# A change to a kernel

A Trainium2 kernel in Tile. Each change is traced through the code before it is run; then its result is given, and at the end why.

## The inputs

From the reference program:

~~~python
D_MODEL = 1024
BATCH = 1
SEQ = 1024
DEPTH = 2
DEC_BATCH = 8
DEC_SEQ = 1
PAST_LEN = 8192
PAGE_SIZE = 128
N_META = 16
N_MIXERS = 2
N_SSD_LAYERS = (DEPTH + 1) // 2
N_LRU_LAYERS = DEPTH // 2
CONV_WIDTH = 4
EPS = 1e-6
SSD_EXPAND = 2
D_INNER = SSD_EXPAND * D_MODEL
SSD_HEAD_DIM = 64
SSD_HEADS = D_INNER // SSD_HEAD_DIM
SSD_GROUPS = 8
SSD_HPG = SSD_HEADS // SSD_GROUPS
SSD_STATE = 128
SSD_CHUNK = 128
SSD_CONV_DIM = D_INNER + 2 * SSD_GROUPS * SSD_STATE
SSD_IN_DIM = D_INNER + SSD_CONV_DIM + SSD_HEADS
D_RNN = D_MODEL
LRU_BLOCKS = 8
LRU_BLOCK_W = D_RNN // LRU_BLOCKS
LRU_C = 8.0
D_FF = 4 * D_MODEL
kernel_name = "hybrid_ssd_rglru_decode_step"
~~~

The reference program's inputs, by name, type and shape:

~~~text
x_prompt: float32 [1, 1024, 1024]
x_sample: float32 [8, 1, 1024]
state_ssd_conv: float32 [1, 8, 3, 4096]
state_ssd_h: float32 [1, 8, 32, 64, 128]
state_lru_conv: float32 [1, 8, 3, 1024]
state_lru_h: float32 [1, 8, 1024]
meta_tokens: float32 [16, 1024]
norm_mix_pre: float32 [2, 1024]
norm_mix_post: float32 [2, 1024]
norm_ffn_pre: float32 [2, 1024]
norm_ffn_post: float32 [2, 1024]
ssd_w_in: float32 [1, 1024, 6176]
ssd_conv_w: float32 [1, 4, 4096]
ssd_conv_b: float32 [1, 4096]
ssd_dt_bias: float32 [1, 32]
ssd_a_log: float32 [1, 32]
ssd_d: float32 [1, 32]
ssd_norm: float32 [1, 2048]
ssd_w_out: float32 [1, 2048, 1024]
lru_w_in: float32 [1, 1024, 2048]
lru_b_in: float32 [1, 2048]
lru_conv_w: float32 [1, 4, 1024]
lru_conv_b: float32 [1, 1024]
lru_w_a: float32 [1, 8, 128, 128]
lru_b_a: float32 [1, 1024]
lru_w_x: float32 [1, 8, 128, 128]
lru_b_x: float32 [1, 1024]
lru_lambda: float32 [1, 1024]
lru_w_out: float32 [1, 1024, 1024]
lru_b_out: float32 [1, 1024]
ffn_w1: float32 [2, 1024, 4096]
ffn_w2: float32 [2, 4096, 1024]
~~~

## The kernel

This version passes the check below. Parts that the changes do not touch are left out, as marked.

~~~python
# ... lines 1 to 4 stand in the diff
from concourse import mybir
from concourse._compat import with_exitstack
from concourse.masks import make_identity
F32 = mybir.dt.float32
F16 = mybir.dt.float16
I32 = mybir.dt.int32
AF = mybir.ActivationFunctionType
OP = mybir.AluOpType
AX = mybir.AxisListType
PSUM = bass.MemoryType.PSUM
DRAM = bass.MemoryType.DRAM
RED = bass.bass_isa.ReduceOp
EXPSET = "natural_log_exp_and_others"
P = 128
# ... lines 19 to 24 left out
CW = 350
NV = 1048
WC = (350, 350, 348)
E = 1072
G = 8
# ... lines 30 to 38 left out
def offsets(parts):
    off, o = {}, 0
    for n, w in parts:
        off[n] = (o, w)
        o += w
    return off, o
def cols(c):
    return slice(c * CW, c * CW + WC[c])
class Carve:
    def __init__(self, tiles):
        self.free = [[t, 0] for t in tiles]
    def tile(self, shape, dt, name=None):
        n = 1
        for x in shape[1:]:
            n *= x
        for f in self.free:
            t, o = f
            if o + n <= t.shape[-1]:
                f[1] = o + n
# ... lines 58 to 96 stand in the diff
        for lane in list(self.lanes):
            if next(lane, self) is self:
                self.lanes.remove(lane)
    def drain(self):
# ... lines 101 to 117 stand in the diff
        self.tiny = ctx.enter_context(tc.tile_pool(name="tiny", bufs=3))
        self.upool = ctx.enter_context(tc.tile_pool(name="u", bufs=1))
        self.ws = ctx.enter_context(tc.tile_pool(name="ws", bufs=2))
        self.wh = ctx.enter_context(tc.tile_pool(name="wh", bufs=5))
        self.dram = ctx.enter_context(tc.tile_pool(name="dram", bufs=1, space=DRAM))
        self.psp = ctx.enter_context(tc.tile_pool(name="ps", bufs=1, space=PSUM))
        c = self.const
        self.table(EXPSET)
        self.ysctx = ExitStack()
        self.yspool = self.ysctx.enter_context(tc.tile_pool(name="yspool", bufs=1))
        self.v = {}
        for pool, parts, name in ((c, SMALL, "small"), (self.yspool, SSMALL, "ssmall")):
            off, n = offsets(parts)
            t = pool.tile([P, n], F32, name=name)
# ... lines 132 to 138 stand in the diff
                                base=0, channel_multiplier=-1)
        self.ones = c.tile([P, P], F32, name="ones")
        nc.vector.memset(self.ones, 1.0)
        self.eps = c.tile([P, 1], F32, name="eps")
        nc.vector.memset(self.eps, EPS)
        gm = c.tile([P, 5], F32, name="gm")
        for i in range(4):
            nc.vector.tensor_reduce(gm[:, i:i + 1], self.v["gpre"][:, 8 * i:8 * i + 8], axis=AX.X, op=OP.max,
                                    apply_absolute_value=True)
# ... lines 148 to 167 left out
        self.xd = [[self.dram.tile([P, KT * w], F32, name=f"xd{i}{c}") for c, w in enumerate(WC)] for i in range(3)]
        self.yd = [self.dram.tile([P, 4 * NV], F16, name=f"yd{i}") for i in range(G)]
        self.csd = self.dram.tile([288, P], F32, name="csd")
        self.bcd = [self.dram.tile([8, 2, P], F32, name=f"bcd{i}") for i in range(2)]
        self.mad = [self.dram.tile([P, KT * w], F32, name=f"mad{c}") for c, w in enumerate(WC)]
# ... lines 173 to 181 left out
        for l in range(2):
            for b in range(4):
                sp += [(a["w1"][l, 4 * b + s], "H" if b else "h") for s in range(4)]
                for s in range(4):
                    if (l, b) == (0, 2):
                        sp.append((a["w_lru_in"][4 + s], "g"))
                    sp.append((a["w2"][l, 4 * b + s], "S" if b < 3 else "2"))
# ... lines 189 to 192 left out
        self.ready = []
# ... lines 194 to 197 left out
        self.lanes.append(self.wl)
# ... lines 199 to 202 left out
    def pow2(self, b, n, pool, tag):
# ... lines 204 to 207 left out
        nc.vector.tensor_scalar(p.bitcast(I32), q.bitcast(I32), EXPMASK, None, op0=OP.bitwise_and)
        s = pool.tile([P, n], F32, tag="s" + tag, name="s" + tag)
        nc.vector.tensor_scalar(s.bitcast(I32), p.bitcast(I32), -1.0, POW2SUM, op0=OP.mult, op1=OP.add)
# ... lines 211 to 223 left out
    def split(self, w, st, s, parts):
        nc = self.nc
        n = st.shape[-1]
        step = n // parts
        for i in range(parts):
            sl = slice(i * step, (i + 1) * step)
            nc.scalar.activation(w[:, 0, sl], st[:, sl], AF.Copy, scale=s[:, i:i + 1])
            yield
            h = step // 2
            for o in (i * step, i * step + h):
                nc.vector.scalar_tensor_tensor(w[:, 1, o:o + h], st[:, o:o + h], s[:, i:i + 1], w[:, 0, o:o + h],
                                               op0=OP.mult, op1=OP.subtract)
    def wconv(self, st, kind, cols=SW):
        nc, ty = self.nc, self.tiny
        w = self.wh.tile([P, 2, KT * cols], F16, tag="wh", name="wh") if kind != "g" else None
        if kind in "HS":
            npair = 4 if kind == "H" else NSUM
            wp = self.wh.tile([P, 2, KT * cols], F16, tag="wh", name="wp")[:, :, :3 * npair * P]
# ... lines 242 to 244 left out
        if kind == "a":
            nc.scalar.activation(w[:, 0], st, AF.Abs, accum_out=rm)
        elif kind in "dhH":
            nc.vector.tensor_reduce(rm, st, axis=AX.X, op=OP.max, apply_absolute_value=True)
        elif kind == "g":
# ... lines 250 to 272 left out
        if kind in "HS":
            s, inv = self.quarter(s, inv)
        if kind in "2S":
# ... lines 276 to 278 left out
        if kind in "HS":
# ... lines 280 to 282 left out
        if kind in "HS":
            w = (w, wp)
        self.ready.append((w, inv, self.hidden_scale(gb, inv) if kind in "hH" else None))
# ... lines 286 to 292 left out
    def sums(self, wp, st, s, npair, parts):
# ... lines 294 to 297 left out
        for ks, sk in groups:
            for o, a in ((0, q(0, 0, ks)), (1, q(0, 1, ks)), (2, q(1, 1, ks))):
                hi, lo = wp[:, 0, o, ks], wp[:, 1, o, ks]
# ... lines 301 to 305 left out
        tt = nc.gpsimd.tensor_tensor
# ... lines 307 to 312 left out
    def product(self, ps, i, w, B, T, npair):
# ... lines 314 to 322 left out
        ops = [(lq(l, k), rq(r, k)) for k in range(npair) for l, r in ((0, 0), (0, 1), (1, 0))]
# ... lines 324 to 329 left out
    def chain(self, ps, ops):
# ... lines 331 to 333 left out
        def load(src, kind, cols=SW):
# ... lines 335 to 388 left out
    def new_u(self):
        U = self.upool.tile([P, 3, KT, 2, CW], F16, tag="u", name="U")
# ... lines 391 to 400 left out
        self.tab(r, r, AF.Exp, scale=-0.5)
# ... lines 402 to 425 left out
    def boundary(self, m, ss, xc, piece, ipost, xdst, ipre, U, pool):
        nc = self.nc
        c, lo, hi = piece
        n = hi - lo
        gp = self.v["gpost"][:, 8 * ipost:8 * ipost + 8]
        yield
        r = self.rstd(ss, D, pool, n)
        yield
        if ipre is None:
            dst = xdst.rearrange("p (k c) -> p k c", k=KT)[:, :, lo:hi]
            nv = KT if hi < WC[c] else 6
            for k in range(KT):
                if k >= nv:
                    nc.scalar.activation(m[:, k], m[:, k], AF.Copy, scale=gp[:, k:k + 1])
                    nc.gpsimd.tensor_tensor(m[:, k], m[:, k], r, op=OP.mult)
                    nc.gpsimd.tensor_tensor(xc[:, k], xc[:, k], m[:, k], op=OP.add)
                else:
                    nc.vector.scalar_tensor_tensor(m[:, k], m[:, k], gp[:, k:k + 1], r, op0=OP.mult, op1=OP.mult)
                    nc.vector.tensor_tensor(xc[:, k], xc[:, k], m[:, k], op=OP.add)
                if k % 2:
                    nc.sync.dma_start(dst[:, k - 1:k + 1], xc[:, k - 1:k + 1])
                if k == 3:
                    yield
            return
        ss2 = pool.tile([P, CW], F32, tag="ss", name="ss", bufs=2)[:, :n]
        for k in range(KT):
            nc.vector.scalar_tensor_tensor(m[:, k], m[:, k], gp[:, k:k + 1], r, op0=OP.mult, op1=OP.mult)
            nc.vector.tensor_tensor(xc[:, k], xc[:, k], m[:, k], op=OP.add)
            self.add_square(ss2, xc[:, k], k == 0, pool)
            if k == 3:
                yield
        nc.gpsimd.dma_start(xdst.rearrange("p (k c) -> p k c", k=KT), xc)
        yield
        yield
        yield
        yield from self.normed([xc[:, k] for k in range(KT)], ss2, ipre, U[:, c, :, 0, :n], U[:, c, :, 1, :n], pool)
        self.udone.add(c)
    def last_phase(self, ws, act, ipost, xsrc, xdst, ipre, evac, pre=None, split0=None):
        nc = self.nc
        pool = self.bnd
        U = self.new_u()
        self.ahead = 1
        self.udone = set()
        pieces = [(c, 0, WC[c]) for c in range(3)]
        if ipre is None:
            pieces[2:] = [(2, 0, 224), (2, 224, WC[2])]
        for piece in pieces:
            c, lo, hi = piece
            n = hi - lo
            if c == 2:
                self.ahead = 2
            if lo:
# ... lines 478 to 480 left out
                xc = pool.tile([P, KT, CW], F32, tag="xc", name="xc")[:, :, :n]
            nc.sync.dma_start(xc, xsrc[c].rearrange("p (k c) -> p k c", k=KT)[:, :, lo:hi])
            ss = pool.tile([P, CW], F32, tag="ss", name="ss", bufs=2)[:, :n]
            m = self.u_rows(U, c)[:, :, lo:hi]
            if pre is not None:
                pre(c, m)
            part = lambda k, c: tuple(z[:, lo:hi] for z in act(k, c))
            pss = {}
            if c == 0 and split0:
                for mm in range(KT):
                    pss[mm] = self.mm()
                    self.bundle(pss[mm][:, :n], ws[mm // 2][0], mm % 2, part, c, kts=range(split0), last=False)
                    self.tick()
            for mm in range(KT):
                w, inv = ws[mm // 2]
                if mm in pss:
                    ps = pss[mm]
                    self.bundle(ps[:, :n], w, mm % 2, part, c, kts=range(split0, KT), first=False)
# ... lines 499 to 504 left out
            self.lanes.append(self.boundary(m, ss, xc, piece, ipost, xdst[c], ipre, U, pool))
    def open_bnd(self):
        self.bndctx = ExitStack()
        self.bnd = self.bndctx.enter_context(self.tc.tile_pool(name="bnd", bufs=1, side="right", reuse_waits="tile"))
    def first_phase(self, strips, act, evac):
        for cc in ((0, 1), (2,)):
            for c in cc:
                while c not in self.udone:
# ... lines 513 to 515 left out
            for s, w in enumerate(strips):
# ... lines 517 to 523 left out
    def ssd(self):
# ... lines 525 to 527 left out
        U = self.upool.tile([P, 2, KT, NV], F16, tag="u", name="U")
        self.uact = lambda k, c: (U[:, 0, k, cols(c)], U[:, 1, k, cols(c)])
        with tc.tile_pool(name="dts", bufs=1) as dts:
            with tc.tile_pool(name="rows", bufs=1, reuse_waits="tile") as rows, \
                    tc.tile_pool(name="tmp", bufs=1, reuse_waits="tile") as tmp:
# ... lines 533 to 536 left out
                dtt = Carve([rows.tile([P, 2, T], F32, tag="yf", name="dtt", bufs=2)
                             .rearrange("p t c -> p (t c)") for _ in range(2)])
                dtp = self.dt_phase(U, dts, dtt, self.wneed())
                next(dtp)
                next(dtp)
                next(dtp)
                for _ in px:
                    next(dtp, None)
                pe = self.fill(0)
                for i in range(6):
# ... lines 547 to 553 stand in the diff
                self.table(EXPSET)
                for g in range(G):
                    self.mmtags = ["mm0", "mm1", "mm2", "mm3"]
                    last = g == G - 1
                    if g:
                        pe = self.fill(g)
                    slots = self.ssd_group(g)
                    nslot = 13
                    span = 15 if g else 10
                    pos = 0
                    for si in range(nslot):
                        next(slots, None)
                        while pos < span * (si + 1) // nslot:
                            next(pe, None)
                            pos += 1
                    for _ in slots:
                        pass
                    if not last:
                        self.silu_x(g + 1)
                        for _ in pe:
                            pass
                        self.silu_z(g)
                        self.table(EXPSET)
                        self.lanes.append(self.group_norm(g))
                    else:
                        self.mmtags = alltags
                        self.silu_z(g)
                        self.table(EXPSET)
                        self.lanes.append(self.group_norm(g))
                        for _ in pe:
                            pass
# ... lines 585 to 589 left out
    def start_x(self, c):
        rows = self.rows
        room = None
        if c == 1:
            x = [rows.tile([P, E + 3], F32, tag="conv", name="xc", bufs=8)[:, :3 * CW] for _ in range(3)]
        else:
            nm, n = ("z", 1) if c else ("yf", 2)
            x = [rows.tile([P, 2, T], F32, tag=nm, name="xc", bufs=n).rearrange("p t c -> p (t c)")]
            if c:
                x.append(rows.tile([P, E + 3], F32, tag="pre", name="xc", bufs=2)[:, :2 * CW])
            else:
                t = rows.tile([P, 2, T], F32, tag=nm, name="xc", bufs=n).rearrange("p t c -> p (t c)")
                x.append(t[:, :2 * CW])
                room = t[:, 2 * CW:].rearrange("p (k c) -> p k c", c=CW)
        src = self.xT[c].rearrange("p (k c) -> p k c", k=KT)
        out = []
        for t in x:
            t = t.rearrange("p (k c) -> p k c", c=CW)
            n = min(t.shape[1], KT - len(out))
# ... lines 609 to 613 left out
        return out, room
    def start_norm(self, U, c, x, sq, ufs):
# ... lines 616 to 635 left out
        for h in range(2):
            ks = slice(4 * h, 4 * h + 4)
            nc.scalar.activation(U[:, 0, ks, cs], ufs[h], AF.Copy)
        yield
        for h, eng in enumerate((nc.gpsimd if c == 0 else nc.vector, nc.vector)):
            ks = slice(4 * h, 4 * h + 4)
            eng.tensor_tensor(U[:, 1, ks, cs], ufs[h], U[:, 0, ks, cs], op=OP.subtract)
        yield
    def start(self, U):
        nc, rows, tmp, wl = self.nc, self.rows, self.tmp, self.wl
        px = self.proj_x(0, start=True)
        next(px)
        x0, room = self.start_x(0)
        sq = [rows.tile([P, E + 3], F32, tag=t, name="sq", bufs=n) for t, n in (("conv", 8), ("pre", 2))]
        sq = [t[:, i * CW:(i + 1) * CW] for t in sq for i in range(3)]
# ... lines 651 to 657 stand in the diff
        n1, n2 = (self.start_norm(U, c, self.start_x(c)[0], sq, ufs) for c in (1, 2))
# ... lines 659 to 665 stand in the diff
        w, inv, _ = w
        inv = self.undo(inv, self.ginv[:, 0:1])
        ps = self.mm()
        for t in range(10):
            c0 = 24 + 128 * t if t < 8 else (8 if t == 8 else 0)
            i = 0
            for k in range(KT):
                for l, r in ((0, 0), (1, 0), (0, 1)):
                    nc.tensor.matmul(ps[:, 32 * t:32 * t + 32], U[:, l, k, c0:c0 + 128], w[:, r, k, :],
# ... lines 675 to 683 left out
        yield from self.softplus(f(dt), f(x), dtt, N, 2)
        nea = dtt.tile([P, 32], F32, name="nea")
        self.tab(nea, v["alog"], AF.Exp)
# ... lines 687 to 696 left out
        for i in range(3):
            nc.tensor.transpose(cps[:96, 128 * i:128 * i + 128], f(cs)[:, 96 * i:96 * i + 96], self.ident)
# ... lines 699 to 707 left out
        self.tab(f(ecd), tps[:, :256], AF.Exp)
        es = dts.tile([P, 9, 32], F32, name="es")
        self.tab(f(es), f(cs), AF.Exp)
# ... lines 711 to 713 left out
        self.tab(f(dd), f(dd), AF.Exp)
# ... lines 715 to 718 left out
        self.tab(dec, av[:8, 9, :], AF.Exp)
# ... lines 720 to 722 left out
        for q, (src, nm) in enumerate(((dt[:8, 9], "dtfm"), (dec, "decfm"))):
            nc.tensor.transpose(fps[:32, 8 * q:8 * q + 8], src, self.ident[:8, :8])
# ... lines 725 to 728 left out
            fm.append(dts.tile([P, 16, 8], F32, name=nm))
# ... lines 730 to 732 left out
    def softplus(self, out, x, pool, n, parts=1):
# ... lines 734 to 736 left out
        self.tab(e, e, AF.Exp, scale=-1.0)
        w = n // parts
        ps = [tuple(t[:, i * w:(i + 1) * w] for t in (out, x, e, d, z)) for i in range(parts)]
        for _, _, e, d, z in ps:
            nc.vector.tensor_scalar(d, e, 2.0, None, op0=OP.add)
        for _, _, e, d, z in ps:
            nc.vector.reciprocal(d, d)
        for _, _, e, d, z in ps:
            nc.vector.tensor_tensor(e, e, d, op=OP.mult)
        for _, _, e, d, z in ps:
            nc.vector.tensor_tensor(z, e, e, op=OP.mult)
        yield
        for _, _, e, d, z in ps:
            nc.vector.tensor_scalar(d, z, 2.0 / 17, None, op0=OP.mult)
        for c in (15, 13, 11, 9, 7, 5, 3, 1):
            for _, _, e, d, z in ps:
# ... lines 753 to 755 left out
    def evac_ext(self, pre, ps, c, inv, bias=0.0):
        nc = self.nc
        if c == 0:
            dst = pre[:, 0:32].rearrange("p (b s) -> p b s", s=4)[:, :, 3]
            nc.scalar.activation(dst, ps[:, 0:8], AF.Identity, scale=inv, bias=bias)
            nc.scalar.activation(pre[:, 35:35 + 342], ps[:, 8:350], AF.Identity, scale=inv, bias=bias)
        else:
            n = WC[c]
            o = c * CW + 27
            nc.scalar.activation(pre[:, o:o + n], ps[:, :n], AF.Identity, scale=inv, bias=bias)
    def conv_tile(self, pre, out, w4, b1, cvo):
        nc = self.nc
        nc.scalar.activation(out, pre[:, 3:3 + E], AF.Identity, scale=w4[:, 3:4], bias=b1)
        for k in range(3):
            nc.vector.scalar_tensor_tensor(out, pre[:, k:k + E], w4[:, k:k + 1], out, op0=OP.mult, op1=OP.add)
        nc.gpsimd.tensor_copy(cvo[:, 0:3], pre[:, 1072:1075])
        nc.gpsimd.tensor_copy(cvo[:, 3:27].rearrange("p (b s) -> p b s", s=3),
                              pre[:, 0:32].rearrange("p (b s) -> p b s", s=4)[:, :, 1:4])
    def new_pre(self, state, tag="pre", bufs=2):
        nc = self.nc
        pre = self.rows.tile([P, E + 3], F32, tag=tag, name="pre", bufs=bufs)
        nc.gpsimd.tensor_copy(pre[:, 0:32].rearrange("p (b s) -> p b s", s=4)[:, :, 0:3],
                              state.rearrange("p (b s) -> p b s", s=3))
        nc.gpsimd.memset(pre[:, 32:35], 0.0)
        return pre
    def proj_x(self, g, start=False):
# ... lines 782 to 797 left out
        def strip():
            w, inv, _ = self.wneed()
# ... lines 800 to 816 left out
        else:
            for s in range(2):
                w, inv = strip()
                for m in range(2):
                    j = 2 * s + m
                    pre = self.new_pre(st[:, j])
# ... lines 823 to 837 left out
    def proj_z(self, g):
# ... lines 839 to 841 left out
        w, inv, _ = self.wneed()
# ... lines 843 to 857 left out
    def ssd_group(self, g):
# ... lines 859 to 864 left out
        ident, tri = self.ident, self.tri
# ... lines 866 to 874 left out
        def pe_a(i, cb):
            Q, tt, es, _ = dims(i)
# ... lines 877 to 881 left out
        def spread(i):
            Q, tt, es, _ = dims(i)
# ... lines 884 to 887 left out
        def ew_a(i, tp, cb):
            Q, tt, es, _ = dims(i)
# ... lines 890 to 906 left out
        def pe_b(i):
            Q, tt, es, _ = dims(i)
# ... lines 909 to 917 left out
        def ew_b(i, st, yo):
            Q, tt, es, _ = dims(i)
# ... lines 920 to 933 left out
        def pe_c(i, cb):
            Q = dims(i)[0]
# ... lines 936 to 939 left out
        def ew_c(i, cb):
            Q, tt, es, c0 = dims(i)
# ... lines 942 to 944 left out
        def sample_bc():
# ... lines 946 to 948 left out
            row = tmp.tile([8, 2, 128], F32, tag="yt", name="row", bufs=2)
# ... lines 950 to 1033 left out
    def half_a(self):
# ... lines 1035 to 1039 left out
        for s in range(4):
            w, inv, _ = self.wneed()
# ... lines 1042 to 1053 left out
    def half_b(self, hb):
# ... lines 1055 to 1065 left out
        for s in range(4):
            w, inv, _ = self.wneed()
            ws.append((w, self.undo(inv, self.ginv[:, 4:5])))
        def pre(c, m):
# ... lines 1070 to 1073 left out
    def ffn(self, l):
        nc, tc, ty = self.nc, self.tc, self.tiny
        act = self.uact
        ctx = ExitStack()
        fp = ctx.enter_context(tc.tile_pool(name=f"ffn{l}", bufs=1, reuse_waits="tile"))
        acc = fp.tile([P, 3, KT, CW], F32, tag="acc", name="acc")
        HT = fp.tile([P, 3, NSUM, 3, 2, CW // 2], F16, name="HT")
        U = self.U
        sctx = ExitStack()
        for b in range(4):
# ... lines 1084 to 1106 left out
            if b == 0:
                self.first_phase([self.wneed() for _ in range(3)], act, evac)
                sp = sctx.enter_context(tc.tile_pool(name=f"sum{l}", bufs=1, side="right", reuse_waits="tile"))
# ... lines 1110 to 1120 left out
            else:
                while tl in self.lanes:
                    self.tick()
                for s in range(4):
                    w, _, ti = self.wneed()
# ... lines 1126 to 1130 left out
            if b < 3:
                for s in range(4):
                    w, inv, _ = self.wneed()
# ... lines 1134 to 1144 left out
            else:
# ... lines 1146 to 1148 left out
                def evac2(piece, mm, ps, inv, o):
                    c, lo, hi = piece
# ... lines 1151 to 1165 left out
        for src, hi, lo in ((f[:, 0], t1[:, 0], t1[:, 1]), (f[:, 1:4], t234[:, :, 0], t234[:, :, 1])):
# ... lines 1167 to 1188 left out
        at = {1: pa[:, 0], 6: pa[:, 1], 5: pb[:, 0], 7: pb[:, 1], 3: pc[:, 0], 4: pc[:, 1], 2: pd[:, 0]}
# ... lines 1190 to 1210 left out
    def lru(self):
# ... lines 1212 to 1222 left out
        for _ in self.softplus(spn, ngl, sm, 8):
# ... lines 1224 to 1242 left out
        def strip():
            w, inv, _ = self.wneed()
# ... lines 1245 to 1247 left out
        lq = pctx.enter_context(tc.tile_pool(name="lpair", bufs=1, reuse_waits="tile"))
        hdone = set()
        def pair_lane():
            gw = E // 4
            for p2 in range(4):
                js = (2 * p2, 2 * p2 + 1)
                while js[1] not in xr:
                    yield
                rs = {}
                for j in js:
                    wab = lq.tile([P, 2, 128], F32, tag="wab", name="wab", bufs=2)
                    nc.sync.dma_start(wab, a["w_ab"][:, j])
                    for i, (nm, b1) in enumerate((("rr", "lba"), ("ri", "lbx"))):
                        o = lq.tile([P, E], F32, tag=nm, name=nm, bufs=2)
                        for q in range(4):
                            es = slice(q * gw, (q + 1) * gw)
                            ps = self.mm()
                            nc.tensor.matmul(ps[:, :gw], wab[:, i], xr[j][:, es], start=True, stop=True)
                            self.tab(o[:, es], ps[:, :gw], AF.Sigmoid, bias=v[b1][:, j:j + 1])
                        rs[j, i] = o
                    yield
                for j in js:
                    th = lq.tile([P, E], F32, tag="rt", name="rt", bufs=2)
                    rs[j, 2] = th
                    self.tab(th, rs[j, 0], AF.Tanh, scale=a8[:, j:j + 1])
                for j in js:
                    self.tab(rs[j, 0], rs[j, 0], AF.Exp, scale=n8[:, j:j + 1])
# ... lines 1275 to 1281 left out
                for j in js:
                    self.tab(rs[j, 2], rs[j, 2], AF.Sqrt)
# ... lines 1284 to 1296 left out
        self.lanes.append(pair_lane())
# ... lines 1298 to 1316 left out
        sy, py = self.pow2(yb, 1, sm, "y")
        yinv = one("yinv")
        nc.vector.tensor_scalar(yinv, py, 2.0 ** -14, None, op0=OP.mult)
        def y_lane(p2):
            while p2 not in hdone:
                yield
            js = (2 * p2, 2 * p2 + 1)
            for j in js:
                gt = Y[:, j].bitcast(F32).rearrange("p s c -> p (s c)")
                self.tab(gt, gt, AF.Gelu_apprx_tanh)
# ... lines 1327 to 1336 left out
        for s in range(4):
# ... lines 1338 to 1347 left out
            self.lanes.append(y_lane(s))
# ... lines 1349 to 1352 left out
        self.table(EXPSET)
        self.open_bnd()
        yact = lambda k, c: (Y[:, k, 0, cols(c)], Y[:, k, 1, cols(c)])
        def evac2(piece, mm, ps, inv, o):
            nc.scalar.activation(o, ps, AF.Identity, scale=inv, bias=v["lbout"][:, mm:mm + 1])
        ws = []
        for s in range(4):
            w, inv, _ = self.wneed()
            ws.append((w, self.undo(inv, yinv)))
# ... lines 1362 to 1374 stand in the diff
def _fm(x):
    n = x.shape[-1] // P
    return np.moveaxis(x.reshape(x.shape[:-1] + (n, P)), (-1, -2), (0, 1))
def _layout(i):
    f = np.float32
    o = {}
    xt = np.concatenate([i["x_sample"][:, 0], i["meta_tokens"], i["x_prompt"][0]], 0)
    xt = xt.reshape(NV, KT, P).transpose(2, 1, 0)
    xs = [np.ascontiguousarray(xt[:, :, cols(c)]).reshape(P, KT * WC[c]) for c in range(3)]
    o["x01"], o["x2"] = np.stack(xs[:2], 0), xs[2]
    idx = []
    for g in range(G):
        xo, bo, co = 2048 + 256 * g, 4096 + 128 * g, 5120 + 128 * g
        idx += list(range(xo, xo + 256)) + list(range(bo, bo + 128)) + list(range(co, co + 128))
        idx += list(range(256 * g, 256 * g + 256))
    w = i["ssd_w_in"][0]
    o["w_ssd_in"] = _strips(w[:, idx], 24)
    o["w_dt"] = _strips(w[:, 6144:], 1)[0]
    cidx = []
    for g in range(G):
        cidx += list(range(256 * g, 256 * g + 256)) + list(range(2048 + 128 * g, 2176 + 128 * g))
        cidx += list(range(3072 + 128 * g, 3200 + 128 * g))
    wo = i["ssd_w_out"][0]
    o["w_ssd_out"] = np.concatenate([_strips(wo[:1024], 4), _strips(wo[1024:], 4)], 0)
    o["w_lru_in"] = np.concatenate([_strips(i["lru_w_in"][0][:, 1024:], 4), _strips(i["lru_w_in"][0][:, :1024], 4)], 0)
    o["w_lru_out"] = _strips(i["lru_w_out"][0], 4)
    o["w_ab"] = np.ascontiguousarray(np.stack([i["lru_w_a"][0].transpose(1, 0, 2), i["lru_w_x"][0].transpose(1, 0, 2)], 2))
    o["w1"] = np.stack([_strips(i["ffn_w1"][l], 16) for l in range(2)], 0)
    o["w2"] = np.stack([np.concatenate([_strips(i["ffn_w2"][l][1024 * b:1024 * b + 1024], 4) for b in range(4)], 0)
                        for l in range(2)], 0)
    sc = _fm(i["state_ssd_conv"][0][:, :, cidx])
    o["ssd_cst"] = np.ascontiguousarray(sc.reshape(P, G, 4, 24).transpose(1, 0, 2, 3))
    o["lru_cst"] = np.ascontiguousarray(_fm(i["state_lru_conv"][0]).reshape(P, 8, 24))
    h0 = i["state_ssd_h"][0].reshape(NB, G, 2, P, P)
    o["ssd_h0"] = np.ascontiguousarray(h0.transpose(1, 3, 2, 0, 4))
    bc = lambda x: np.broadcast_to(x, (P, x.size))
    pre = [i["norm_mix_pre"][0], i["norm_ffn_pre"][0], i["norm_mix_pre"][1], i["norm_ffn_pre"][1]]
    post = [i["norm_mix_post"][0], i["norm_ffn_post"][0], i["norm_mix_post"][1], i["norm_ffn_post"][1]]
    lb = i["lru_b_in"][0]
    parts = dict(gpre=np.concatenate([_fm(x) for x in pre], 1), gpost=np.concatenate([_fm(x) for x in post], 1),
                 ng=_fm(i["ssd_norm"][0]), cw=_fm(i["ssd_conv_w"][0][:, cidx]), cb=_fm(i["ssd_conv_b"][0][cidx]),
                 dsk=_fm(np.repeat(i["ssd_d"][0], 64)), dtb=bc(i["ssd_dt_bias"][0]), alog=bc(i["ssd_a_log"][0]),
                 lcw=_fm(i["lru_conv_w"][0]), lcb=_fm(i["lru_conv_b"][0]),
                 lbin=_fm(np.concatenate([lb[1024:], lb[:1024]])), lba=_fm(i["lru_b_a"][0]), lbx=_fm(i["lru_b_x"][0]),
                 lam=_fm(i["lru_lambda"][0]), lbout=_fm(i["lru_b_out"][0]), lh0=_fm(i["state_lru_h"][0]),
                 hpair=(np.arange(P)[:, None] // 2 == np.arange(16)).astype(f),
                 hpar=(np.arange(P)[:, None] % 2 == np.arange(P) // 64).astype(f))
    for name, ps in (("small", SMALL), ("ssmall", SSMALL)):
        o[name] = np.ascontiguousarray(np.concatenate([parts[n].reshape(P, w) for n, w in ps], 1))
# ... lines 1424 to 1426 left out
def _unlayout(r):
    y = [t.reshape(P, KT, -1).transpose(2, 1, 0).reshape(-1, D) for t in (r["y01"][0], r["y01"][1], r["y2"])]
    y = np.concatenate(y, 0)
    y_s, y_p = y[0:8].reshape(NB, 1, D), y[24:].reshape(1, SEQ, D)
    def conv_out(c):
        n = c.shape[1]
# ... lines 1433 to 1436 left out
    tiles = [c[g, :, j] for j in (0, 1) for g in range(G)]
    order = [c[g, :, j] for g in range(G) for j in (0, 1)] + [c[g, :, 2] for g in range(G)] + [c[g, :, 3] for g in range(G)]
    sp, ss = conv_out(np.stack(order, 1))
# ... lines 1440 to 1444 left out
    return tuple(np.ascontiguousarray(x) for x in out)
def kernel(**inputs):
    import concourse.bacc as _bacc
    from concourse import tile as _tile
    from concourse.bass_utils import run_bass_kernel_spmd as _run
    arrays = _layout({k: np.asarray(v) for k, v in inputs.items()})
    nc = _bacc.Bacc("TRN2", target_bir_lowering=False, num_devices=1)
    aps = {n: nc.dram_tensor(n, list(x.shape), mybir.dt.from_np(x.dtype), kind="ExternalInput").ap()
           for n, x in arrays.items()}
    for n, s in OUTS.items():
        aps[n] = nc.dram_tensor(n, list(s), F32, kind="ExternalOutput").ap()
    with _tile.TileContext(nc) as tc:
        tile_trunk(tc, aps)
    r = _run(nc, [arrays], core_ids=[0]).results[0]
    return _unlayout({n: np.asarray(r[n]) for n in OUTS})
~~~

## The check

Each version is built for the chip and then run in the instruction-level simulator with its race detector on. The run must end, and the outputs must be finite and agree with the reference within bounds. A version can fail by a data race, a semaphore race, a deadlock, NaN or inf, wrong values, a read of memory that it has not written, or a refusal by the build. The simulator fills memory that was never written with NaN and refuses most reads of bytes that still belong to an earlier tile. Tile gives a tile its slot at its first write; tiles of one tag take their slots in the order in which the code first writes them, while other ready work may be reordered; a deadlock over slots is found when the kernel is built.

## Change 1, to the kernel above

~~~diff
--- before.py
+++ after.py
@@ -1,4 +1,6 @@
+import heapq
 from contextlib import ExitStack
+from functools import lru_cache
 import numpy as np
 import concourse.bass as bass
 import concourse.tile as tile
@@ -58,39 +60,291 @@
                 v = t[:shape[0], o:o + n]
                 return v if len(shape) == 2 else v.rearrange("p (a b) -> p a b", a=shape[1])
         raise ValueError("no room")
-class Queue:
-    def __init__(self, tc, eng):
-        self.tc, self.eng, self.hold, self.prev = tc, eng, False, None
-    def __getattr__(self, name):
-        f = getattr(self.eng, name)
-        def call(*args, **kw):
-            if self.prev is None:
-                r = f(*args, **kw)
+class Order:
+    ENG = {"PE": 0, "DVE": 1, "Activation": 2, "Pool": 3, "SP": 4}
+    BYTES = {F32: 4, I32: 4, F16: 2}
+    BASE, TOP = 16384, 229344
+    SETS = {"Exp": 1, "Ln": 1, "Silu": 2, "Sigmoid": 3, "Tanh": 4, "Sqrt": 5, "Gelu_apprx_tanh": 6}
+    def __init__(self, tc, chain):
+        self.tc, self.chain = tc, chain
+    @staticmethod
+    def cells(a):
+        t = a.tensor
+        if not hasattr(t, "cap_key"):
+            return None
+        if t.space == PSUM:
+            return t, slice(None)
+        ap = tuple(tuple(x) for x in a.ap)
+        size = Order.BYTES[a.dtype]
+        if t.space == DRAM:
+            n = t.shape[-1] * Order.BYTES[t.dtype] // size
+            if len(t.shape) != 2 or ap[0] != (n, t.shape[0]):
+                return t, slice(None)
+            return t, Order.row(a.offset % n, ap[1:], size)
+        return t, Order.row(a.offset % ap[0][0] if ap[0][0] else a.offset, ap[1:], size)
+    @staticmethod
+    @lru_cache(None)
+    def row(off, ap, size):
+        idx = np.array([off])
+        for s, n in ap:
+            if s:
+                idx = (idx[:, None] + s * np.arange(n)).ravel()
+        h = size // 2
+        idx = np.unique((idx[:, None] * h + np.arange(h)).ravel())
+        return slice(int(idx[0]), int(idx[-1]) + 1) if len(idx) == idx[-1] - idx[0] + 1 else idx
+    @staticmethod
+    def length(i, kind, outs, ins):
+        n = max([int(np.prod([x[1] for x in list(a.ap)[1:]] or [1])) for a in outs + ins] or [1])
+        scal = sum(all(x[1] == 1 for x in list(a.ap)[1:]) for a in ins)
+        eng = str(i.engine).split(".")[-1]
+        if kind == "InstLoadActFuncSet":
+            return 20
+        if kind == "InstDMACopy":
+            return 350 if eng == "SP" else 600
+        if eng == "PE":
+            c = int(np.prod([x[1] for x in list(outs[0].ap)[1:]]))
+            if ins[0].dtype == F32:
+                t = 2 * max(110, c / 1.2 + 2)
+                return t / 2 if tuple(i.tile_size)[1] < 128 else t
+            return max(30, c / 2.4 + 2.2)
+        if eng == "DVE":
+            if kind == "InstReciprocal":
+                return 150 + 6 * n
+            if "InstTensorScalarPtr" == kind and i.is_tensor_tensor_scan:
+                return 150 + 2.08 * n
+            return 65 + n / 0.96 + 65 * min(scal, 2) * (n > 1) + 80 * (len(outs) > 1)
+        if eng == "Activation":
+            return 90 + 0.83 * n + 90 * scal + 190 * (len(outs) > 1)
+        if kind == "InstPartitionAllReduce":
+            return 600
+        if kind == "InstTensorTensor":
+            return 200 + 2.19 * n
+        return 110 + 6 * n if kind == "InstTensorCopy" else 110 + n
+    def graph(self):
+        self.ops, self.eng, self.dur, self.lat, self.dma, pre = [], [], [], [], [], []
+        writer, readers, users, slots, place = {}, {}, {}, {}, {}
+        self.after, self.shut, self.room = {}, [], []
+        of, prev, state = {}, None, 0
+        order, begun, first, bank = {}, {}, {}, {}
+        for i in self.tc.nc.cur_bb.bb.instructions:
+            kind = type(i).__name__
+            if kind == "BassTilePoolBoundary":
+                self.boundary(i, order, users, pre)
+                prev = None
+                continue
+            outs = [a.bass_ap for a in i.outs if hasattr(a, "bass_ap")]
+            ins = [a.bass_ap for a in i.ins if hasattr(a, "bass_ap")]
+            eng = self.ENG[str(i.engine).split(".")[-1]]
+            d = self.length(i, kind, outs, ins)
+            key = None
+            if eng == 0:
+                a = outs[0]
+                key = (a.tensor.name, a.offset, str(a.ap))
+            if key is not None and key == prev and not i.start_tensor_calc:
+                n = len(self.ops) - 1
+                self.ops[n].append(i)
+                self.dur[n] += d
             else:
-                with self.tc.issue_after(self.prev.ins):
-                    r = f(*args, **kw)
-            if self.hold:
-                self.prev = r
-            return r
-        return call
-class Engines:
-    def __init__(self, tc):
-        self.nc = tc.nc
-        self.scalar, self.vector, self.gpsimd, self.tensor = self.queues = [
-            Queue(tc, e) for e in (tc.nc.scalar, tc.nc.vector, tc.nc.gpsimd, tc.nc.tensor)]
-    def __getattr__(self, name):
-        return getattr(self.nc, name)
-    def hold(self, on):
-        for q in self.queues:
-            q.hold = on
-    def release(self):
-        for q in self.queues:
-            q.prev = None
+                n = len(self.ops)
+                self.node([i], eng, d)
+                pre.append(set())
+                if kind == "InstDMACopy":
+                    a = outs[0]
+                    self.dma[n] = int(np.prod([x[1] for x in a.ap])) * self.BYTES[a.dtype] / 360
+                    self.lat[n] = 2000
+            if eng == 0:
+                prev = key
+            of[i.name] = n
+            p = pre[n]
+            regs = [a for a in i.ins if not hasattr(a, "bass_ap")]
+            if kind == "InstRegisterMove":
+                self.reg = n
+            elif kind == "InstTensorScalarAffineSelect" and hasattr(self, "reg"):
+                p.add(self.reg)
+            for a, wr in [(a, False) for a in ins] + [(a, True) for a in outs]:
+                c = self.cells(a)
+                if c is None:
+                    continue
+                t, idx = c
+                nm = t.name
+                if nm not in writer:
+                    first[nm] = []
+                    k = order.setdefault(t.cap_key, [])
+                    place[nm] = (t, k, len(k))
+                    k.append(t)
+                    size = int(np.prod(t.shape[1:])) * self.BYTES[t.dtype] // 2
+                    writer[nm], readers[nm], users[nm] = np.full(size + 1, -1), [], set()
+                if t.space == PSUM:
+                    p.add(bank.get(nm, -1))
+                    bank[nm] = n
+                w = writer[nm]
+                u = set(w[idx].tolist())
+                p.update(u)
+                if wr and u == {-1} and first[nm][-1:] != [n]:
+                    first[nm].append(n)
+                if wr:
+                    m = np.zeros(len(w), bool)
+                    m[idx] = True
+                    keep = []
+                    for r, ridx in readers[nm]:
+                        hit = m[ridx]
+                        if hit.any():
+                            p.add(r)
+                        if not hit.all():
+                            keep.append((r, ridx))
+                    readers[nm] = keep
+                    w[idx] = n
+                else:
+                    if not readers[nm] or readers[nm][-1][0] != n or readers[nm][-1][1] is not idx:
+                        readers[nm].append((n, idx))
+                users[nm].add(n)
+                if wr and nm not in begun.setdefault(n, set()):
+                    begun[n].add(nm)
+                    tt, k, j = place[nm]
+                    b = tt.tag_meta.bufs
+                    if j >= b:
+                        p.update(users.get(k[j - b].name, ()))
+                    else:
+                        p.add(self.after.get(tt.cap_key, -1))
+            p.discard(-1)
+            p.discard(n)
+        for x, y in zip(self.chain, self.chain[1:]):
+            pre[of[y.name]].add(of[x.name])
+        self.behind = [[] for _ in pre]
+        self.before = [[] for _ in pre]
+        for k in order.values():
+            f = [first[t.name] for t in k]
+            for x, y in ((x, y) for a, b in zip(f, f[1:]) for x in a for y in b):
+                if x < y and x not in pre[y]:
+                    self.behind[x].append(y)
+                    self.before[y].append(x)
+        self.pre = [sorted(p) for p in pre]
+        assert all(not p or p[-1] < n for n, p in enumerate(self.pre))
+        self.func = [self.SETS.get(str(o[0].func).split(".")[-1], 0) if o and type(o[0]).__name__ == "InstActivation" else 0
+                     for o in self.ops]
+        for n, o in enumerate(self.ops):
+            if o and type(o[0]).__name__ == "InstLoadActFuncSet":
+                self.func[n] = 1
+    def boundary(self, i, order, users, pre):
+        if i.op != "alloc":
+            for r in self.room:
+                if r[0] == i.bass_pool_name:
+                    r[1] = False
+            return
+        info = next(p for p in self.tc.info.pools if p.alloc_inst.name == i.name)
+        tags = {}
+        for t in i.bass_pool_tiles:
+            if t.space == bass.MemoryType.SB:
+                tags[t.cap_key] = t.tag_meta.bufs * -(-t.tag_meta.max_size_bytes // P // 32) * 32
+        right = str(info.side) == "right"
+        mine = [r for r in self.room if r[1] and r[2] == right]
+        n = sum(tags.values())
+        lo = min([r[3] for r in mine] + [self.TOP]) - n if right else max([r[4] for r in mine] + [self.BASE])
+        p = set()
+        for r in self.room:
+            if not r[1] and r[3] < lo + n and lo < r[4]:
+                for k in r[5]:
+                    for t in order.get(k, ())[-8:]:
+                        p.update(users[t.name])
+        if p:
+            for k in tags:
+                self.after[k] = len(self.ops)
+            self.node([], 5, 0)
+            pre.append(p)
+        self.room.append([i.bass_pool_name, True, right, lo, lo + n, list(tags)])
+    def node(self, ins, eng, d):
+        self.ops.append(ins)
+        self.eng.append(eng)
+        self.dur.append(d)
+        self.lat.append((200, 140, 160, 100, 100, 0)[eng])
+        self.dma.append(0)
+    def run(self, prio, back=False):
+        n = len(self.ops)
+        succ = self.succ if not back else self.pre
+        also, against = (self.behind, self.before) if not back else (self.before, self.behind)
+        left = [len(p) + len(q) for p, q in zip(self.pre if not back else self.succ, against)]
+        ready = [0.0] * n
+        start = [0.0] * n
+        wait = [[] for _ in range(6)]
+        run = [[] for _ in range(6)]
+        free = [0.0] * 6
+        channel, table = 0.0, 0
+        for i in range(n):
+            if not left[i]:
+                heapq.heappush(wait[self.eng[i]], (0.0, i))
+        for _ in range(n):
+            best = None
+            for e in range(6):
+                if run[e]:
+                    t = free[e]
+                elif wait[e]:
+                    t = max(free[e], wait[e][0][0])
+                else:
+                    continue
+                if best is None or t < best[0]:
+                    best = (t, e)
+            t, e = best
+            while wait[e] and wait[e][0][0] <= t:
+                i = heapq.heappop(wait[e])[1]
+                heapq.heappush(run[e], (prio[i], i))
+            i = heapq.heappop(run[e])[1]
+            d = self.dur[i]
+            if self.func[i] and self.func[i] != table:
+                table = self.func[i]
+                d += 1283
+            start[i] = t
+            free[e] = end = t + d
+            if self.dma[i]:
+                channel = max(end, channel) + self.dma[i]
+                end = channel
+            for s in also[i]:
+                ready[s] = max(ready[s], t if not back else t + self.dur[i] - self.dur[s])
+                left[s] -= 1
+                if not left[s]:
+                    heapq.heappush(wait[self.eng[s]], (ready[s], s))
+            for s in succ[i]:
+                x = end + (0 if self.eng[s] == e and not self.dma[i if not back else s] else self.lat[i if not back else s])
+                if x > ready[s]:
+                    ready[s] = x
+                left[s] -= 1
+                if not left[s]:
+                    heapq.heappush(wait[self.eng[s]], (ready[s], s))
+        self.span = max(free)
+        return start
+    def apply(self, rounds=4):
+        self.graph()
+        n = len(self.ops)
+        self.succ = [[] for _ in range(n)]
+        for i, p in enumerate(self.pre):
+            for j in p:
+                self.succ[j].append(i)
+        best = None
+        prio = list(range(n))
+        for r in range(rounds):
+            start = self.run(prio)
+            if best is None or self.span < best[0]:
+                best = (self.span, start)
+            end = self.run([-s for s in start], back=True)
+            prio = [-s - d for s, d in zip(end, self.dur)]
+            self.say(r)
+        self.queue(best[1])
+    def say(self, r):
+        pass
+    def queue(self, start):
+        last = {}
+        info = lambda: mybir.DependencyInfo(mybir.DependencyClass.NoSync, mybir.DependencyReason.DATA)
+        for i in sorted(range(len(self.ops)), key=lambda i: (start[i], i)):
+            o, e = self.ops[i], self.eng[i]
+            if not o:
+                continue
+            if e in last:
+                self.tc.add_manual_dep(o[0], last[e].name, info(), reason="order")
+            last[e] = o[-1]
 class Body:
     def __init__(self, ctx, tc, a):
-        self.ctx, self.tc, self.nc, self.a = ctx, tc, Engines(tc), a
+        self.ctx, self.tc, self.nc, self.a = ctx, tc, tc.nc, a
         self.lanes = []
-        self.last_tab = None
+        self.tabs = []
         self.mmi = 0
         self.yfs = {}
     def tick(self):
@@ -101,17 +355,9 @@
         while any(l is not self.wl for l in self.lanes):
             self.tick()
     def tab(self, *args, **kw):
-        if self.last_tab is None or self.nc.scalar.hold:
-            self.last_tab = self.nc.scalar.activation(*args, **kw)
-        else:
-            with self.tc.issue_after(self.last_tab.ins):
-                self.last_tab = self.nc.scalar.activation(*args, **kw)
+        self.tabs.append(self.nc.scalar.activation(*args, **kw).ins)
     def table(self, name):
-        if self.last_tab is None:
-            self.last_tab = self.nc.scalar.preload_act_table_set(name)
-        else:
-            with self.tc.issue_after(self.last_tab.ins):
-                self.last_tab = self.nc.scalar.preload_act_table_set(name)
+        self.tabs.append(self.nc.scalar.preload_act_table_set(name).ins)
     def setup(self):
         nc, tc, ctx = self.nc, self.tc, self.ctx
         self.const = ctx.enter_context(tc.tile_pool(name="const", bufs=1))
@@ -132,7 +378,7 @@
             nc.sync.dma_start(t, self.a[name])
             self.v.update({m: t[:, o:o + w] for m, (o, w) in off.items()})
         self.ident = c.tile([P, P], F32, name="ident")
-        make_identity(tc.nc, self.ident)
+        make_identity(nc, self.ident)
         self.tri = self.yspool.tile([P, P], F32, name="tri")
         nc.gpsimd.memset(self.tri, 1.0)
         nc.gpsimd.affine_select(self.tri, self.tri, pattern=[[1, P]], compare_op=OP.is_ge, fill=0.0,
@@ -547,7 +793,6 @@
                     next(pe)
                     if i > 2:
                         next(dtp, None)
-                nc.release()
                 for _ in dtp:
                     pass
                 self.silu_x(0)
@@ -651,7 +896,6 @@
         sq.append(tmp.tile([P, CW], F32, tag="gsq", name="sq", bufs=2))
         uf = tmp.tile([P, 2, 8, 128], F32, tag="h0", name="uf").rearrange("p t b n -> p (t b n)")[:, :4 * CW]
         ufs = [uf.rearrange("p (k c) -> p k c", k=4), room]
-        nc.hold(True)
         n0 = self.start_norm(U, 0, x0, sq, ufs)
         next(n0)
         next(wl)
@@ -659,7 +903,6 @@
         for x in (n0, wl, n0, wl, n0, wl, n0, wl, wl, n1, wl, px, wl, px, n1, n2, px, n1, n1, n1, wl, px, wl, wl, wl,
                   px, n2, px, n2, n2, n2, wl, wl, px, wl, px, wl):
             next(x)
-        nc.hold(False)
         return px
     def dt_phase(self, U, dts, dtt, w):
         nc, v = self.nc, self.v
@@ -1362,13 +1605,16 @@
         self.last_phase(ws, yact, 2, self.xd[1], self.xd[2], 3, evac2, split0=6)
         sctx.close()
 @with_exitstack
-def tile_trunk(ctx, tc, a):
+def trace_trunk(ctx, tc, a):
     b = Body(ctx, tc, a)
     b.setup()
     b.ssd()
     b.ffn(0)
     b.lru()
     b.ffn(1)
+    return b.tabs
+def tile_trunk(tc, a):
+    Order(tc, trace_trunk(tc, a)).apply()
 def _strips(w, ns):
     k, n = w.shape
     return np.ascontiguousarray(w.reshape(k // P, P, ns, n // ns).transpose(2, 1, 0, 3).reshape(ns, P, -1))
~~~

### Trace

1. The diff, hunk by hunk.
- Imports: `heapq` and `lru_cache` are added.
- `Queue` and `Engines` go. `Order` comes in: it builds a dependency graph of the traced instructions, simulates a schedule, and adds one NoSync edge between neighbours on each engine. It touches every pool tag, with no new tile, shape or operand.
- `Body.__init__`: `self.nc` is the bare `tc.nc`, and `tabs` replaces `last_tab`.
- `tab` and `table` lose `issue_after` and only record the instruction in `tabs`.
- `make_identity(nc, ...)` now names the same object as `tc.nc`.
- `nc.release()`, `nc.hold(True)` and `nc.hold(False)` go.
- `tile_trunk` becomes `trace_trunk` plus `Order(...).apply()`.

2. Removed waits. The removed `issue_after` blocks gave NoSync edges only, in two places: the start section on four engines, and the chain of table activations. The chain returns as `pre[of[y.name]].add(of[x.name])` and reaches the queue through `queue`. Semaphores come from Tile's own access history, and `add_manual_dep` only adds edges to it. A gap in the model of `Order` therefore drops no data wait. The change can go wrong through a Python error, a dependency cycle, or an order that starves a slot.

3. Is the instruction list complete when `apply` runs? `trace_trunk` carries `@with_exitstack`, so the pools close on its return, while `TileContext` is still open in `kernel`. `graph` walks `self.tc.nc.cur_bb.bb.instructions` with both kinds of boundary present: `i.op != "alloc"` marks `r[1] = False`. The printed loops are all plain Python loops, which unroll. The attributes `cap_key`, `tag_meta`, `bass_pool_tiles`, `tile_size` and `info.pools` belong to the builder, and the Trainium skill does not say whether they exist as used.

4. Python lookups.
- `BYTES` holds F32, I32 and F16, the three dtypes that the printed lines use; a left-out line with another dtype would raise a `KeyError`.
- `ENG` holds five engines, matching `nc.tensor`, `vector`, `scalar`, `gpsimd`, `sync`.
- The table load has no tile operand: `or [1]` gives `n = 1` and `length` returns 20.
- Bounds of `writer`: a `pre` tile `[P, 1075]` F32 has `size = 1075*4//2 = 2150` and 2151 cells. The read `pre[:, 1072:1075]` gives `h = 2` and cells 2144 to 2149, inside.
- `xc.bitcast`-style views scale by the view's own dtype in `row`, so an F32 view of an F16 tile lands on two cells per element.

5. Matmul grouping. In `dt_phase`, `t = 0` writes `ps[:, 0:32]` with 8 × 3 = 24 matmuls. The first opens a node and the other 23 join it, if the left-out flags start only at the first. `t = 1` has another offset, so another key. `t = 9` writes columns 288 to 320, inside one 512-column bank. Can a merge break the assert `p[-1] < n`? A merge takes `n = len(self.ops) - 1`, while `prev` changes only under `if eng == 0` or at a boundary. If a non-PE instruction were traced between two matmuls of one key, the second would join that foreign node. In the printed chains the loops hold only matmuls. The split chain in `last_phase` is checked apart: the first loop ends on `pss[7]`, and the second resumes on `pss[0]` with `first=False`, so the key differs and a new node opens. The bodies of `bundle`, `chain` and `product` are left out.

6. Can a group's later matmuls be overtaken? `queue` ties `o[0]` of the next node behind `last[e] = o[-1]`. Inside a node the matmuls write the same PSUM bytes, which Tile tracks as WAW. For PSUM `cells` returns `slice(None)` and `p.add(bank.get(nm, -1))` chains every access to one PSUM tile in trace order. The `first_mm` sequence within each tile therefore stays as traced. The Trainium skill's page "PSUM — Partial Sum Buffer" states that `first_mm` clears the bits of the whole bank; two live tiles do not share a bank, so a chain on another `pss` tile between the two halves leaves the partial sum's bits set.

7. Can the new edges form a cycle with Tile's data edges? A true dependency A before B that is in `pre` gives `ready[B] >= end` of A, so `start[B] > start[A]` for any A with a positive duration. All model edges then point forward in `(start, i)`, and so do the queue edges. A cycle needs a Tile dependency that the model lacks and the schedule reverses. The candidates:
- Same bytes: RAW and WAW by `p.update(u)`, WAR by `if hit.any(): p.add(r)`. Partitions are ignored, which only adds edges.
- DRAM tiles: `csd` `[288, P]` read through another view fails `ap[0] != (n, t.shape[0])` and takes the whole tile; `bcd` is 3-D and does likewise.
- External outputs have no `cap_key`, so `cells` returns `None` and two stores to one output are unordered in the model. The final stores `dst[:, k - 1:k + 1]` for k = 1, 3, 5, 7 and pieces 0:224 and 224:348 are disjoint bytes. Whether Tile ties such interleaved ranges together, or `U[:, 0, ks, cs]` of different `c`, is builder behaviour that the printed lines do not decide.

8. Slots within a tag. For `wh` with `bufs=5`, tile 5 gets `users` of tile 0 by `p.update(users.get(k[j - b].name, ()))`, tile 6 those of tile 1, and so on to the last. `users` holds only what was traced before that write; a later user of tile 0 would have blocked the passing version in the same way. First writes keep trace order through `behind` and `before`: `left` counts them and `ready[s] >= t`, with ties broken by index. `place` numbers tiles by first access, matching slot assignment at first write. For `conv` with `bufs=8`, the three `xc` tiles and `sq` take j below 8 and wait only on `after`.

9. Pool reuse. `boundary` estimates addresses from `BASE = 16384` to `TOP = 229344` (224 KiB is 229376, so 32 bytes lower). A new pool waits on the users of the last 8 tiles of each tag in overlapping closed pools; 8 covers the largest printed `bufs`. Only SB tiles enter `tags`, and the one printed PSUM pool lives throughout. The suspicion is a wrong estimate: a first write in `sum{l}`, `bnd` or `ffn{l}` queued ahead of a user of the bytes it really replaces would deadlock at build. `p.add(self.after.get(tt.cap_key, -1))` closes it whenever the estimate matches the allocator. The sizes of several pools are left out, so the match cannot be summed.

10. Activation tables. Non-chain ScalarE work can now move between chain members: Copy, Identity and Abs in the printed lines. The Trainium skill's page "ScalarE: Activation LUTs" says these cheap functions are in every set, so their results do not depend on the active one. The chain keeps `table(EXPSET)` before its Exp calls.

11. The register edge `p.add(self.reg)` keeps each `affine_select` behind its latest `InstRegisterMove`. A later move overtaking an earlier select is not modelled; the moves have no predecessors. `tri` uses `fill=0.0`, and the lines of `make_identity` are not printed.

12. Weighing. No operand, shape or data wait changes, so a race, NaN or unwritten read has no printed source. The possible faults rank as a slot or cycle deadlock (steps 7, 9), then a builder refusal (steps 3 to 5), then the register order (step 11); none is certain from the printed lines. The riskiest access is the first write into a pool that reuses closed space, closed by `p.add(self.after.get(tt.cap_key, -1))`. The forecast is a pass, with a deadlock at build the likeliest alternative.

Verdict before the run: it passes the check (chance of passing: 57 in 100).

### Result

The version deadlocked.

~~~text
DeadlockException: Deadlock detected!
Tile xc_10357 (needed by I-10358, InstDMACopy from kernel.py::728) is waiting for a slot of tag 'xc' (without tag= or offset=, a tile's tag is its name) of pool 'bnd' (bufs=1); all of that tag's slots are held by xc_10066.
If the tiles on a line above must be live at the same time, raise bufs= for their tag or give some of them another tag.
  line 1702, in kernel: with _tile.TileContext(nc) as tc:
~~~

## Trying a fix

The message leaves I-10358, the DMA that first writes xc_10357, without the only slot of `xc` in `bnd`, which xc_10066 holds. `last_phase` appends `self.boundary(...)` only at the end of a piece, and the next piece traces its `xc` load before that lane is ticked. The lane's reads and writes of the old `xc` are therefore traced after the new load. `p.update(users.get(k[j - b].name, ()))` copies only users traced so far, so the load can be queued ahead of work that the old tile's release needs. Step 8 wrongly holds that the passing version would block likewise; it could reorder, while `queue` fixes each engine's order. The repair must add later users for every tag, since `ss` and other lane tiles run the same risk.

~~~diff
--- before.py
+++ after.py
@@ -127,4 +127,5 @@
         of, prev, state = {}, None, 0
         order, begun, first, bank = {}, {}, {}, {}
+        turns, late = [], {}
         for i in self.tc.nc.cur_bb.bb.instructions:
             kind = type(i).__name__
@@ -205,4 +206,5 @@
                     if j >= b:
                         p.update(users.get(k[j - b].name, ()))
+                        turns.append((n, k[j - b].name))
                     else:
                         p.add(self.after.get(tt.cap_key, -1))
@@ -221,4 +223,27 @@
         self.pre = [sorted(p) for p in pre]
         assert all(not p or p[-1] < n for n, p in enumerate(self.pre))
+        for n, nm in turns:
+            m = {x for x in users[nm] if x > n}
+            if m:
+                late.setdefault(n, set()).update(m)
+        succ, left = [[] for _ in pre], []
+        for n, (p, q) in enumerate(zip(self.pre, self.before)):
+            need = p + q + sorted(late.get(n, ()))
+            left.append(len(need))
+            for x in need:
+                succ[x].append(n)
+        todo = [n for n, x in enumerate(left) if not x]
+        for n in range(len(left)):
+            while todo:
+                for s in succ[todo.pop()]:
+                    left[s] -= 1
+                    if not left[s]:
+                        todo.append(s)
+            if left[n] > 0:
+                late.pop(n)
+                left[n] = 0
+                todo.append(n)
+        for n, m in late.items():
+            self.pre[n] += sorted(m)
         self.func = [self.SETS.get(str(o[0].func).split(".")[-1], 0) if o and type(o[0]).__name__ == "InstActivation" else 0
                      for o in self.ops]
~~~

Every write of a tile now waits in the model for all users of the tile `bufs` places earlier, including those traced later, so the `xc` load is queued behind the old boundary. `run` counts predecessors and does not need them in index order. Tags that free slots out of order could form a cycle; the pass over `left` drops the late edges of a stuck node. Such a dropped edge, or a wrong pool estimate, could still leave a deadlock. A pass is somewhat likelier than not. Chance of passing: 62 in 100.

The patched version passed the check.

The run confirms that adding the later users cures the fault for the check; the patched version was not run on a chip. It does not show whether any stuck node lost its late edges, or test that branch alone. Where `bufs` exceeds 1, the late edges wait for one particular earlier tile even if another slot is free. "Every write" excepts nodes whose late edges are dropped.

## Why change 1 failed

By Tile's rule, a slot is freed only after all users of its tile, wherever they are traced. Before the change, `Engines` wrapped four engines and put no order edges on `sync`, so other ready work could pass a waiting load. The message does not name the instruction that the release of xc_10066 needed and that stood behind the load in the new order, so that part of the cycle is read from the code.

No program is built. The Trainium skill's page "DMA: Bandwidth & Descriptors" puts a DMA's semaphore wait on the issuing sequencer.

On a chip. The build stops while the instructions are being ordered, so no program exists and nothing reaches a chip.

The trace in hindsight. Step 8 went wrong: "`users` holds only what was traced before that write; a later user of tile 0 would have blocked the passing version in the same way." The first half is the gap itself; the second is false. The step ran only `wh` and `conv` and never visited the tag `xc` in `bnd`, although the printed `lanes.append(self.boundary(...))`, the opening `yield` of `boundary` and the next piece's `dma_start(xc, ...)` show the trace order.

Step 7 stated the right condition, but omitted slot release from its candidates. Step 12 rightly ranked a slot or cycle deadlock first, but it took this from steps 7 and 9, not from step 8, and therefore named the wrong riskiest access. The counts of steps 4, 5 and 9 (2150, 2144 to 2149, 288 to 320, 32 bytes) hold. The patched version leaves the address estimate and the `self.after` edge of step 9 and the register edge of step 11 as they were.

To carry over. When a change pins each engine's queue order from its own dependency model, check for every tag whether a tile's users are traced after the first write of the tile that needs its slot. A model that collects users during the walk misses them, and a wait that was harmless under free reordering can then close a cycle.
